# A change to a kernel

A Trainium2 kernel in raw Bass. Each change is traced through the code before it is run; then its result is given, and at the end why.

## The inputs

From the reference program:

~~~python
D_MODEL = 1024
BATCH = 1
SEQ = 1024
DEPTH = 2
N_EVEN = (DEPTH + 1) // 2
N_ODD = DEPTH // 2
HEAD_DIM = 64
ATTN_HEADS = D_MODEL // (2 * HEAD_DIM)
ATTN_KV_HEADS = max(1, ATTN_HEADS // 4)
WINDOW = 128
ATTN_BLOCK = 128
SSM_D_INNER = D_MODEL // 2
SSM_HEAD_DIM = 64
SSM_HEADS = SSM_D_INNER // SSM_HEAD_DIM
SSM_GROUPS = 2
SSM_D_STATE = 128
SSM_CONV = 4
SSM_CHUNK = 128
SSM_CONV_CH = SSM_D_INNER + 2 * SSM_GROUPS * SSM_D_STATE
Q_COLS = ATTN_HEADS * HEAD_DIM
KV_COLS = ATTN_KV_HEADS * HEAD_DIM
MIX_WIDTH = Q_COLS + SSM_D_INNER
IN_COLS = Q_COLS + 2 * KV_COLS + SSM_D_INNER + SSM_CONV_CH + SSM_HEADS
CONV_CH = D_MODEL
CONV_KERNEL = 31
MOE_GROUPS = 4
MOE_EXPERTS_PER_GROUP = 8
MOE_EXPERTS = MOE_GROUPS * MOE_EXPERTS_PER_GROUP
MOE_TOP_K = 2
EXPERT_FF = D_MODEL // 2
MOE_BLOCK = 128
RMS_EPS = 1e-6
LN_EPS = 1e-5
kernel_name = 'hybrid_swa_ssd_conformer_hmoe'
~~~

The reference program's inputs, by name, type and shape:

~~~text
x: float32 [1, 1024, 1024]
mix_norm_g: float32 [1, 1024]
w_in: float32 [1, 1024, 2312]
q_norm_g: float32 [1, 64]
k_norm_g: float32 [1, 64]
attn_sinks: float32 [1, 8]
ssm_conv_w: float32 [1, 4, 1024]
ssm_conv_b: float32 [1, 1024]
ssm_dt_bias: float32 [1, 8]
ssm_a_log: float32 [1, 8]
ssm_d: float32 [1, 8]
ssm_out_norm_g: float32 [1, 512]
w_out: float32 [1, 1024, 1024]
conv_norm_g: float32 [1, 1024]
conv_w_pw1: float32 [1, 1024, 2048]
conv_b_pw1: float32 [1, 2048]
conv_w_dw: float32 [1, 31, 1024]
conv_b_dw: float32 [1, 1024]
conv_ln_g: float32 [1, 1024]
conv_ln_b: float32 [1, 1024]
conv_w_pw2: float32 [1, 1024, 1024]
conv_b_pw2: float32 [1, 1024]
moe_norm_g: float32 [2, 1024]
moe_w_group: float32 [2, 1024, 4]
moe_b_group: float32 [2, 4]
moe_w_expert: float32 [2, 1024, 32]
moe_b_expert: float32 [2, 4, 8]
moe_w_gate_up: float32 [2, 32, 1024, 1024]
moe_w_down: float32 [2, 32, 512, 1024]
~~~

## The kernel

This version passes the check below. Parts that the changes do not touch are left out, as marked.

~~~python
from contextlib import ExitStack
import math
import numpy as np
import concourse.bass as bass
import concourse.mybir as mybir
from concourse.alu_op_type import AluOpType as ALU
F32 = mybir.dt.float32
I32 = mybir.dt.int32
BF16 = mybir.dt.bfloat16
ACT = mybir.ActivationFunctionType
AX = mybir.AxisListType
P = 128
D = 1024
T = 1024
NT = T // P
KD = D // P
DH = 64
# ... lines 18 to 26 left out
TAPS = 31
HALO = TAPS - 1
CT = D // P
NG, EG = 4, 8
# ... lines 31 to 33 left out
NR = NG + NE
# ... lines 35 to 43 left out
LOGITS_EARLY = (0, 3)
# ... lines 45 to 54 left out
    def __init__(self, eng, sem, per=None):
        self.eng, self.sem, self.per, self.base, self.n = eng, sem, per, 0, 0
# ... lines 57 to 59 left out
        self.base, self.n = turn * self.per, 0
# ... lines 61 to 95 left out
            self.ident = sb("ident", [P, P])
# ... lines 97 to 99 left out
            self.ps = ctx.enter_context(nc.psum_tensor("ps", [P, 8, 512], F32))
# ... lines 101 to 108 left out
            self.w_router = [sb("w_router", [P, KD, NR])] * 2
# ... lines 110 to 112 left out
            self.m_ss, self.m_rstd = sb("m_ss", [P, NT]), sb("m_rstd", [P, NT])
            self.early_gu = sb("early_gu", [P, CT * (HALO + T)])
            self.early_wd = sb("early_wd", [P, KF * D])
            self.c_rows = sb("c_rows", [P, D // 2])
# ... lines 117 to 130 left out
def load_router(k, sp, n):
    I = k.i
# ... lines 133 to 139 left out
def mixer(k):
    nc, x, ident, upper, ones, mhalf, ps = k.nc, k.x, k.ident, k.upper, k.ones, k.mhalf, k.ps
    I = k.i
    G_IN, CONV_B, CONV_W, G_SSM, G_QK, ROWS = 0, 1, 2, 6, 7, 8
    with ExitStack() as ctx:
        sb = lambda name, shape, dt=F32: ctx.enter_context(nc.sbuf_tensor(name, shape, dt))
        sem = semaphores(nc, ctx)
# ... lines 147 to 150 left out
        par = sb("m_par", [P, KD, ROWS])
# ... lines 152 to 157 left out
        rstd = sb("rstd", [P, NT])
        hn = sb("hn", [P, D])
        hT = hn[:, :].rearrange("p (k t) -> p k t", k=KD)
# ... lines 161 to 202 left out
        yT = sb("m_yT", [P, KD, P])
# ... lines 204 to 217 left out
        pv_out, y_out, yT_ready, x_added = sem("pv_out"), sem("y_out"), sem("yT_ready"), sem("x_added")
# ... lines 219 to 229 left out
        tile_squared, tile_rstd = sem("tile_squared"), sem("tile_rstd")
# ... lines 231 to 476 left out
        def _(dve):
            def normalise(c, p):
                dve.tensor_scalar(hn[:, :].unsqueeze(1), x[:, at(c), :], rstd[:, at(c)], None, ALU.mult).then_inc(hn_ready, 1)
            def hT_evacuate(c, p):
                dve.wait_ge(hn_turned, c + 1)
                for half in range(2):
                    dve.tensor_tensor(hT[:, 4 * half:4 * half + 4, :], ps[:, TR + half, :].rearrange("p (k t) -> p k t", k=4),
                                      par[:, 4 * half:4 * half + 4, G_IN:G_IN + 1].to_broadcast([P, 4, P]), ALU.mult).then_inc(hT_ready, 1)
# ... lines 485 to 495 left out
            def convolve(c, p, half):
                dve.wait_ge(x0_out if half == 0 else x1_out, c + 1)
                tiles = range(4 * half, 4 * half + 4)
                for j in range(SCONV):
                    for t in tiles:
                        src, w = cb[:, t, j:j + P], par[:, t, CONV_W + j:CONV_W + j + 1]
                        if j == 0:
                            ins = dve.tensor_scalar(cv[:, t, :], src, w, par[:, t, CONV_B:CONV_B + 1], ALU.mult, ALU.add)
                        else:
                            ins = dve.scalar_tensor_tensor(out=cv[:, t, :], in0=src, scalar=w, in1=cv[:, t, :], op0=ALU.mult, op1=ALU.add)
                        ins.then_inc(conv_done, 1)
                    if j < SCONV - 1:
                        dve.wait_ge(conv_done, 32 * c + 16 * half + 4 * (j + 1))
# ... lines 509 to 556 left out
            def add_to_x(c):
                for half, bank in enumerate(out_banks(c)):
                    dve.wait_ge(o_done, 2 * c + half + 1)
                    dve.tensor_tensor(x[:, at(c), 512 * half:512 * half + 512], ps[:, bank:bank + 1, :],
                                      x[:, at(c), 512 * half:512 * half + 512], ALU.add).then_inc(x_added, 1)
# ... lines 562 to 803 left out
def moe(k, layer):
    nc, x, ident, upper, ones, mhalf, ps, I = k.nc, k.x, k.ident, k.upper, k.ones, k.mhalf, k.ps, k.i
    PAD = 1 << 16
    EARLY = LOGITS_EARLY[layer]
    w_router, b_router, g_moe, gates = k.w_router[layer], k.b_router[layer], k.g_moe[layer], k.gates
# ... lines 809 to 814 left out
    with ExitStack() as ctx:
        sb = lambda name, shape, dt=F32: ctx.enter_context(nc.sbuf_tensor(f"{name}{layer}", shape, dt))
        sem = semaphores(nc, ctx, str(layer))
# ... lines 818 to 837 left out
        ss, rstd = k.m_ss, k.m_rstd
# ... lines 839 to 856 left out
        M = early([P, 2, NT, NE], 1)
# ... lines 858 to 909 left out
        zeroed = sem("zeroed")
# ... lines 911 to 926 left out
        GATE, UP, DOWN = 2, 3, 4
# ... lines 928 to 1117 left out
        def _(pe):
# ... lines 1119 to 1124 left out
            def route(i):
                pe.wait_ge(x_copied, 2 * (i - EARLY) + 2)
                for j in range(KD):
                    mm = pe.matmul(ps[:, LOGITS, i * NR:(i + 1) * NR], xT[:, i % 2, j, :], w_router[:, j, :], start=(j == 0), stop=(j == KD - 1))
                mm.then_inc(routed, 1)
# ... lines 1130 to 1222 left out
        def _(dve):
# ... lines 1224 to 1252 left out
            for j in range(2):
# ... lines 1254 to 1258 left out
                ins = tt(M[:, j, :, :].rearrange("p i (g e) -> p i g e", g=NG), go[:].unsqueeze(3).to_broadcast([P, NT, NG, EG]),
                         met[:].unsqueeze(2).to_broadcast([P, NT, NG, EG]), ALU.mult)
                if j == 0:
                    ins.then_inc(dve_link, 1)
# ... lines 1263 to 1268 left out
            tt(ex[:], top[1][:], top[0][:], ALU.subtract).then_inc(ex_in, 1)
# ... lines 1270 to 1276 left out
            dve.wait_ge(dve_link, link.base + link.n)
# ... lines 1278 to 1281 left out
            for j in range(2):
                tt(R[:, NT * j:NT * j + NT, :], pos_row[:, :].unsqueeze(1).to_broadcast([P, NT, P]),
                   rank_sel[:, NT * j:NT * j + NT].unsqueeze(2).to_broadcast([P, NT, P]), ALU.is_equal).then_inc(rows_ready, 1)
# ... lines 1285 to 1298 left out
            for half in range(2):
                dve.tensor_copy(tabT_rows[:].rearrange("p b (g h t) -> p h b g t", h=2, t=TB // 2)[:, half, :, :, :],
                                ps[:, TABLE, half * P // 2:(half + 1) * P // 2].rearrange("p (b t) -> p b t", t=TB // 2).unsqueeze(2)
                                .to_broadcast([P, P // TB, 4, TB // 2])).then_inc(tab_ready, 1)
# ... lines 1303 to 1311 left out
            link(tt(cmp[:], eid[:, :].unsqueeze(2).to_broadcast([P, NE, NE]), place[:, :].unsqueeze(1).to_broadcast([P, NE, NE]), ALU.is_equal))
            dve.wait_ge(spread, 2)
            row_index(ps[:, TOTALS, FIXED:NE], FIXED, NE)
            link(tt(cmp[:], cmp[:], eid[:, :].unsqueeze(1).to_broadcast([P, NE, NE]), ALU.mult))
# ... lines 1316 to 1320 left out
            def xT_evacuate(p, tokens, out):
                for half in range(2):
                    tt(xT[:, p, 4 * half:4 * half + 4, 0:tokens], ps[:, TRN + half, :].rearrange("p (k t) -> p k t", k=4)[:, :, 0:tokens],
                       g_exp[:, 4 * half:4 * half + 4].unsqueeze(2).to_broadcast([P, 4, tokens]), ALU.mult).then_inc(out, 1)
# ... lines 1325 to 1344 left out
            def count_overflow():
# ... lines 1346 to 1352 left out
                link(tt(excess[:], counts, cap_e[:], ALU.subtract))
                link(ts(extra[:], excess[:], 0.0, None, ALU.is_gt))
                for j in range(1, T // P):
                    link(stt(out=extra[:], in0=excess[:], scalar=float(j * P), in1=extra[:], op0=ALU.is_gt, op1=ALU.add))
            def place_overflow():
                link(dve.tensor_tensor_scan(incl[:], one_row[:], extra[:], 0.0, ALU.mult, ALU.add))
                link(dve.tensor_copy(n_over[:], incl[:, NE - 1:NE]))
                link(tt(cmp[:], incl[:].unsqueeze(1).to_broadcast([P, MAX_OVER, NE]), eid[:].unsqueeze(2).to_broadcast([P, MAX_OVER, NE]), ALU.is_le))
# ... lines 1361 to 1363 left out
                link(tt(shift[:], incl[:], extra[:], ALU.subtract))
                link(stt(out=shift[:], in0=shift[:], scalar=float(P), in1=cap_e[:], op0=ALU.mult, op1=ALU.subtract))
# ... lines 1366 to 1389 left out
            def over(j):
                dve.wait_ge(o_idx, j * 16 + 16)
                ts(over_h[:], over_slot[:], float(T), float(-T), ALU.is_ge, ALU.mult).then_inc(o_index, 1)
# ... lines 1393 to 1406 left out
C_GAIN, C_BA, C_BG, C_BDW, C_LNG, C_LNB, C_ROWS = TAPS, TAPS + 1, TAPS + 2, TAPS + 3, TAPS + 4, TAPS + 5, TAPS + 6
def load_conformer_rows(k, sp):
    I = k.i
    for at0, name, n in ((0, "conv_w_dw", TAPS), (C_GAIN, "conv_norm_g", 1), (C_BA, "conv_b_pw1", 2),
                         (C_BDW, "conv_b_dw", 1), (C_LNG, "conv_ln_g", 1), (C_LNB, "conv_ln_b", 1)):
        src = I[name][0] if n == TAPS else I[name].rearrange("a (n d) -> (a n) d", d=D)
        for half in range(2):
# ... lines 1414 to 1482 stand in the diff
        def _(sp):
# ... lines 1484 to 1504 stand in the diff
            def turn_x(i):
                pe.wait_ge(scale_ready, i + 1)
                if i >= 2:
                    pe.wait_ge(hT_low, i - 1)
                    pe.wait_ge(hT_high, 4 * (i - 1))
                for j in range(KD):
# ... lines 1511 to 1544 stand in the diff
                    mm = pe.transpose(ps[:, TURN1 + j // 4, (j % 4) * P:(j % 4 + 1) * P], conv[:, j, i * P:(i + 1) * P], ident[:])
                mm.then_inc(turned1, 1)
            def turn_back(i):
# ... lines 1548 to 1570 stand in the diff
            pe.wait_ge(hT_low, HT)
            pe.wait_ge(hT_high, 4 * HT)
            project_gate(0)
# ... lines 1574 to 1637 stand in the diff
            def square(i):
                act.wait_ge(x_sum, 2 * i + 2)
                if i:
                    act.wait_ge(squared, i)
                act.activation(junk, x[:, i, :], ACT.Square, accum_out=ss[:, i:i + 1]).then_inc(squared, 1)
            def spread(i):
# ... lines 1644 to 1677 stand in the diff
                    act.wait_ge(turned2, i - 1)
                un = un_of(i)
                for half in range(2):
                    act.activation(un[:, 2 * half:2 * half + 2, :], ps[:, TURN1 + half, :].rearrange("p (a t) -> p a t", a=2), ACT.Identity,
                                   bias=nb[:, i:i + 1], scale=rs[:, i:i + 1]).then_inc(un_ready, 1)
            def silu(i):
                act.wait_ge(turned2, i + 1)
                if i >= 2:
                    act.wait_ge(pw2_done, 2 * i - 2)
                yT = yT_of(i)
# ... lines 1688 to 1737 stand in the diff
                pool.tensor_tensor(rstd[:, i:i + 1], ss[:, i:i + 1], mhalf[:, 0:1], ALU.pow).then_inc(rstd_ready, 1)
            pool.wait_ge(turned, NT)
            for i in range(NT):
                pool.dma_start(x[:, i, :], I["conv_b_pw2"][0, :].partition_broadcast(P), accum_op=ALU.add).then_inc(biased, 16)
            def layer_norm_row(i):
                pool.wait_ge(mv_ready, i + 1)
                link(pool.tensor_scalar(rs[:, i:i + 1], mv[:, i, 1:2], LN_EPS, None, ALU.add))
# ... lines 1745 to 1765 stand in the diff
            pool.tensor_tensor(k.m_rstd[:, 0:SQUARED_EARLY], k.m_ss[:, 0:SQUARED_EARLY], mhalf[:, 0:SQUARED_EARLY], ALU.pow).then_inc(tile_rstd, 1)
        @block.vector
        def _(dve):
            def combine(i):
                dve.wait_ge(y_loaded[i], 32)
                for j, rows_of in enumerate((y0, y1)):
                    if j:
                        dve.wait_ge(x_sum, 2 * i + 1)
                    dve.scalar_tensor_tensor(out=x[:, i, :], in0=rows_of[:, i, :], scalar=k.gates[:, j, i:i + 1], in1=x[:, i, :],
# ... lines 1775 to 1788 stand in the diff
                    dve.bn_stats(stats[:, i, half, :], ps[:, TURN1 + half, :]).then_inc(stats_ready, 1)
                dve.wait_ge(stats_ready, 2 * i + 2)
                dve.bn_aggr(mv[:, i, :], stats[:, i, :, :]).then_inc(mv_ready, 1)
# ... lines 1792 to 1854 stand in the diff
          "moe_norm_g", "moe_w_group", "moe_b_group", "moe_w_expert", "moe_b_expert", "moe_w_gate_up",
          "moe_w_down"]
def kernel(**inputs):
# ... lines 1858 to 1865 left out
    out = nc.dram_tensor("out", (1, T, D), F32, kind="ExternalOutput").ap()
# ... lines 1867 to 1869 left out
~~~

## The check

Each version is built for the chip and then run in the instruction-level simulator with its race detector on. The run must end, and the outputs must be finite and agree with the reference within bounds. A version can fail by a data race, a semaphore race, a deadlock, NaN or inf, wrong values, a read of memory that it has not written, or a refusal by the build. The simulator fills memory that was never written with NaN and refuses most reads of bytes that still belong to an earlier tile.

## Change 1, to the kernel above

~~~diff
--- before.py
+++ after.py
@@ -1414,69 +1414,81 @@
             sp.dma_start(k.c_rows[C_ROWS * half + at0:C_ROWS * half + at0 + n, :], src[:, D // 2 * half:D // 2 * half + D // 2]).then_inc(k.rows_loaded, 16)
 def conformer(k):
     nc, x, ident, mhalf, ps, I = k.nc, k.x, k.ident, k.mhalf, k.ps, k.i
-    PE_TAPS = (4, 2)
-    PE_TAPS_ADDED = (4, 1)
-    ADDED = 3
     HALF = T // 2
     HT = NT // 2
-    UNITS = 2 * CT
-    added_units = [unit for unit in range(UNITS) if unit % CT != CT - 1]
-    pe_taps = lambda unit: (PE_TAPS_ADDED if unit in added_units else PE_TAPS)[unit // CT]
-    added_taps = lambda unit: ADDED if unit in added_units else 0
-    dve_taps = lambda unit: TAPS - pe_taps(unit) - added_taps(unit)
-    added_before = lambda unit, p: sum(ADDED for n, u in enumerate(added_units) if n % 2 == p and u < unit)
-    steps_to = lambda unit: sum(dve_taps(n) + 1 for n in range(unit))
+    HS = 15
+    STREAM = T // 2
+    PAIRS = 16
+    SPLIT = (0, 1, CT - 1)
+    UNIT_AT = ([(0, 0), (1, 0)] + [(c, h) for c in range(2, CT - 1) for h in range(2)]
+               + [(CT - 1, 0), (CT - 1, 1), (0, 1), (1, 1)])
+    UNITS = len(UNIT_AT)
+    PIECES = ([(0, 0, STREAM // 2), (1, 0, STREAM // 2)] + [(c, 0, STREAM) for c in range(2, CT - 1)]
+              + [(CT - 1, 0, STREAM // 2), (CT - 1, STREAM // 2, STREAM), (0, STREAM // 2, STREAM), (1, STREAM // 2, STREAM)])
+    FIRST_HALF_PIECES = CT
+    NP = len(PIECES)
+    ADDED_OF = {n: 4 if PIECES[n][2] - PIECES[n][1] == STREAM else 3 for n in range(NP) if n not in (FIRST_HALF_PIECES - 1, NP - 1)}
+    ADDED = max(ADDED_OF.values())
+    added_taps = lambda n: ADDED_OF.get(n, 0)
+    added_pieces = sorted(ADDED_OF)
+    added_before = lambda n: sum(added_taps(m) for m in range(n))
+    units_for = lambda n: 1 + max(i for i, (c, h) in enumerate(UNIT_AT) if c == PIECES[n][0] and STREAM // 2 * h < PIECES[n][2])
+    steps = lambda n: 2 + PAIRS + 1 + (PAIRS - 1 - added_taps(n) - 1) + (PAIRS - added_taps(n) - 1)
+    steps_to = lambda n: sum(steps(m) for m in range(n))
+    visit_of = [sum(UNIT_AT[i][0] != UNIT_AT[i - 1][0] for i in range(1, n + 1)) for n in range(UNITS)]
+    VISITS = visit_of[-1] + 1
+    channels_of = [UNIT_AT[visit_of.index(v)][0] for v in range(VISITS)]
+    units_to = [max(n for n in range(UNITS) if visit_of[n] == v) + 1 for v in range(VISITS)]
     with ExitStack() as ctx:
         sb = lambda name, shape, dt=F32: ctx.enter_context(nc.sbuf_tensor(name, shape, dt))
         sem = semaphores(nc, ctx)
         w_pw2 = sb("w_pw2", [P, KD, D])
         conv = sb("conv", [P, CT, T])
         hT = sb("c_hT", [P, KD, T])
-        u = k.early_gu[:, :].rearrange("p (c t) -> p c t", c=CT)
+        u = k.early_gu[:, 0:2 * CT * (HS + STREAM)].rearrange("p (s c t) -> p s c t", s=2, c=CT)
         wa, wg = (k.early_wd[:, 2 * KD * P * n:2 * KD * P * (n + 1)].rearrange("p (a k n) -> p a k n", a=2, k=KD) for n in range(2))
         par = sb("par", [P, CT, C_ROWS])
+        gs = sb("gs", [P, CT, PAIRS])
         ss, rstd = sb("c_ss", [P, NT]), sb("c_rstd", [P, NT])
         sig = sb("sig", [P, 2, HALF])
-        diag = sb("diag", [P, 2, max(PE_TAPS), P])
-        prod = sb("prod", [P, 2, ADDED, HALF])
-        acc = sb("acc", [P, 2, HALF])
+        prod = sb("prod", [P, ADDED, T])
+        acc = sb("acc", [P, 2, STREAM])
+        dd = sb("dd", [P, 2, HS + STREAM])
         stats, mv = sb("stats", [P, NT, 2, 6]), sb("mv", [P, NT, 2])
         rs, nb = sb("rs", [P, NT]), sb("nb", [P, NT])
-        scale = prod[:, 0, 0, 0:2 * P].rearrange("p (a t) -> p a t", a=2)
+        scale = prod[:, 0, 0:2 * P].rearrange("p (a t) -> p a t", a=2)
         y0, y1 = conv, w_pw2
         y_rows = k.ybuf.rearrange("(j p n) d -> j p n d", j=2, n=NT)
         tile_squared, tile_rstd = sem("c_tile_squared"), sem("c_tile_rstd")
         un_of = lambda i: hT[:, 4 * (i % 2):4 * (i % 2) + 4, 256:512]
         yT_of = lambda i: hT[:, :, P * (i % 2):P * (i % 2) + P]
+        by_stream = lambda ap: ap.rearrange("p (s t) -> p s t", s=2)
+        in_turn = lambda ap: ap.rearrange("p (t s) -> p s t", s=2)
+        hT_tile = lambda j, i: by_stream(hT[:, j, HALF * (i // HT):HALF * (i // HT) + HALF])[:, :, P // 2 * (i % HT):P // 2 * (i % HT) + P // 2]
         rows_turned, par_ready, x_sum, squared, rstd_ready, scale_ready = (sem(n) for n in (
             "rows_turned", "par_ready", "c_x_sum", "c_squared", "c_rstd_ready", "c_scale_ready"))
         y_loaded = [sem(f"c_y_loaded{i}_") for i in range(NT)]
         turned, hT_low, hT_high, pool_link = sem("c_turned"), sem("hT_low"), sem("hT_high"), sem("c_pool_link")
         w_loaded = [sem("w_loaded0_"), sem("w_loaded1_")]
-        pw2_loaded, zeroed = sem("pw2_loaded"), sem("c_zeroed")
+        pw2_loaded, zeroed, gs_ready = sem("pw2_loaded"), sem("c_zeroed"), sem("gs_ready")
         gate_done, lin_done, sig_ready, gated = sem("gate_done"), sem("lin_done"), sem("sig_ready"), sem("gated")
-        tapped, diag_ready, pe_tapped, conv_ready = sem("tapped"), sem("diag_ready"), sem("pe_tapped"), sem("conv_ready")
-        prod_ready, added = sem("prod_ready"), [sem("added0_"), sem("added1_")]
+        tapped, conv_ready = sem("tapped"), sem("conv_ready")
+        prod_ready, added = sem("prod_ready"), sem("added")
         turned1, stats_ready, mv_ready, nb_ready = sem("turned1"), sem("stats_ready"), sem("mv_ready"), sem("nb_ready")
         un_ready, biased, turned2, yT_ready, pw2_done, x_added = (sem(n) for n in (
             "un_ready", "biased", "turned2", "c_yT_ready", "pw2_done", "c_x_added"))
         r_scaled, r_turned, r_copied, r_done, r_kept = sem("r_scaled"), sem("r_turned"), sem("r_copied"), sem("r_done"), sem("r_kept")
         EARLY = LOGITS_EARLY[1]
         w_router, g_moe = k.w_router[1], k.g_moe[1]
-        rT = [sig[:, :, :].rearrange("p a (k t) -> p (a k) t", t=P), diag[:, :, :, :].rearrange("p a n t -> p (a n) t"),
+        rT = [sig[:, :, :].rearrange("p a (k t) -> p (a k) t", t=P), prod[:, 0, :].rearrange("p (k t) -> p k t", t=P),
               acc[:, :, :].rearrange("p a (k t) -> p (a k) t", t=P)]
-        R_BANK = (0, 1, 2)
-        R_LOGITS = 3
         block = ctx.enter_context(nc.Block())
-        GATE, LIN, TAP, TURN1, TURN2 = 0, 1, 3, 4, 6
-        TURN_CONV_IN = {9: 0, 10: 1, 12: 2, 14: 3}
-        NORMALISE_IN = {9: 0, 11: 1, 13: 2, 15: 3}
-        TURN_BACK_IN = {10: 0, 12: 1, 14: 2}
-        PROJECT_BACK_IN = {10: (0, 0), 11: (0, 1), 12: (1, 0), 13: (1, 1), 14: (2, 0), 15: (2, 1)}
-        pw2_bank = lambda i: TURN2 if i < HT else 2 * (i % 2)
-        def load_w(sp, unit):
+        GATE, LIN, TURN1, TURN2 = 0, 1, 4, 6
+        BACK, R_TURN, R_LOGITS = 0, 2, 3
+        PARAM = 3
+        def load_w(sp, v):
             w = I["conv_w_pw1"].rearrange("a (k p) n -> p (a k) n", p=P)
-            c, p = unit % CT, unit % 2
+            c, p = channels_of[v], v % 2
             sp.dma_start(wg[:, p, :, :], w[:, :, D + c * P:D + c * P + P]).then_inc(w_loaded[p], 16)
             sp.dma_start(wa[:, p, :, :], w[:, :, c * P:c * P + P]).then_inc(w_loaded[p], 16)
         @block.sync
@@ -1484,21 +1496,20 @@
             for i in range(NT):
                 sp.dma_start(y0[:, i, :], y_rows[0, :, i, :]).then_inc(y_loaded[i], 16)
                 sp.dma_start(y1[:, i, :], y_rows[1, :, i, :]).then_inc(y_loaded[i], 16)
-                if i == 2:
+                if i == HT - 1:
                     load_w(sp, 0)
             load_w(sp, 1)
             sp.wait_ge(x_sum, 2 * NT)
             sp.dma_start(w_pw2[:, :, :], I["conv_w_pw2"].rearrange("a (k p) n -> p (a k) n", p=P)).then_inc(pw2_loaded, 16)
-            for unit in range(2, UNITS):
-                sp.wait_ge(lin_done, unit - 1)
-                load_w(sp, unit)
-                if unit == CT:
+            for v in range(2, VISITS):
+                sp.wait_ge(lin_done, units_to[v - 2])
+                load_w(sp, v)
+                if v == CT // 2:
                     load_router(k, sp, 1)
             sp.wait_ge(lin_done, UNITS)
             load_first_down(k, sp, 1)
-            sp.wait_ge(prod_ready, ADDED * len(added_units))
-            sp.wait_ge(pe_tapped, UNITS)
-            sp.wait_ge(conv_ready, UNITS)
+            sp.wait_ge(prod_ready, 2 * added_before(NP))
+            sp.wait_ge(conv_ready, 2 * NP)
             load_first_gate_up(k, sp, 1)
         @block.tensor
         def _(pe):
@@ -1511,34 +1522,25 @@
                     mm = pe.matmul(ps[:, TURN1 + 2 * (i % 2) + j // 4, (j % 4) * P:(j % 4 + 1) * P], x[:, i, j * P:(j + 1) * P], scale[:, i % 2, :],
                                    start=True, stop=True)
                 mm.then_inc(turned, 1)
-            def project_gate(unit):
-                tokens = slice(HALF * (unit // CT), HALF * (unit // CT) + HALF)
-                pe.wait_ge(w_loaded[unit % 2], 32 * (unit // 2 + 1))
-                if unit:
-                    pe.wait_ge(sig_ready, unit)
+            def project_gate(n):
+                h, p = UNIT_AT[n][1], visit_of[n] % 2
+                pe.wait_ge(w_loaded[p], 32 * (visit_of[n] // 2 + 1))
+                if n:
+                    pe.wait_ge(sig_ready, n)
                 for j in range(KD):
-                    mm = pe.matmul(ps[:, GATE, :], wg[:, unit % 2, j, :], hT[:, j, tokens], start=(j == 0), stop=(j == KD - 1))
+                    mm = pe.matmul(ps[:, GATE, :], wg[:, p, j, :], hT[:, j, HALF * h:HALF * h + HALF], start=(j == 0), stop=(j == KD - 1))
                 mm.then_inc(gate_done, 1)
-            def project_lin(unit):
-                tokens = slice(HALF * (unit // CT), HALF * (unit // CT) + HALF)
-                if unit >= 2:
-                    pe.wait_ge(gated, unit - 1)
+            def project_lin(n):
+                h, p = UNIT_AT[n][1], visit_of[n] % 2
+                if n >= 2:
+                    pe.wait_ge(gated, n - 1)
                 for j in range(KD):
-                    mm = pe.matmul(ps[:, LIN + unit % 2, :], wa[:, unit % 2, j, :], hT[:, j, tokens], start=(j == 0), stop=(j == KD - 1))
+                    mm = pe.matmul(ps[:, LIN + n % 2, :], wa[:, p, j, :], hT[:, j, HALF * h:HALF * h + HALF], start=(j == 0), stop=(j == KD - 1))
                 mm.then_inc(lin_done, 1)
-            def convolve(unit):
-                pe.wait_ge(gated, unit + 1)
-                pe.wait_ge(diag_ready, unit + 1)
-                if unit:
-                    pe.wait_ge(conv_ready, unit)
-                for n in range(pe_taps(unit)):
-                    j = dve_taps(unit) + n + HALF * (unit // CT)
-                    mm = pe.matmul(ps[:, TAP, :], diag[:, unit % 2, n, :], u[:, unit % CT, j:j + HALF], start=(n == 0), stop=(n == pe_taps(unit) - 1))
-                mm.then_inc(pe_tapped, 1)
             def turn_conv(i):
-                pe.wait_ge(conv_ready, CT * (i // HT + 1))
-                for p in range(2):
-                    pe.wait_ge(added[p], 16 * added_before(CT * (i // HT + 1), p))
+                pieces = FIRST_HALF_PIECES if i < HT else NP
+                pe.wait_ge(conv_ready, 2 * pieces)
+                pe.wait_ge(added, 16 * added_before(pieces))
                 if i:
                     pe.wait_ge(un_ready, 2 * i)
                 for j in range(CT):
@@ -1548,23 +1550,39 @@
                 pe.wait_ge(un_ready, 2 * i + 2)
                 if i:
                     pe.wait_ge(yT_ready, CT * i)
-                if 0 < i <= HT:
-                    pe.wait_ge(x_added, 2 * i)
                 un = un_of(i)
                 for j in range(CT):
                     mm = pe.transpose(ps[:, TURN2 + j // 4, (j % 4) * P:(j % 4 + 1) * P], un[:, j // 2, (j % 2) * P:(j % 2 + 1) * P], ident[:])
                 mm.then_inc(turned2, 1)
             def project_back(i, half):
                 pe.wait_ge(yT_ready, CT * i + CT)
-                if i >= HT + 2:
-                    pe.wait_ge(x_added, 2 * i - 2)
+                if i:
+                    pe.wait_ge(x_added, 2 * i - 1 + half)
                 yT = yT_of(i)
                 for j in range(CT):
-                    mm = pe.matmul(ps[:, pw2_bank(i) + half, :], yT[:, j, :], w_pw2[:, j, 512 * half:512 * half + 512], start=(j == 0), stop=(j == CT - 1))
+                    mm = pe.matmul(ps[:, BACK + half, :], yT[:, j, :], w_pw2[:, j, 512 * half:512 * half + 512], start=(j == 0), stop=(j == CT - 1))
                 mm.then_inc(pw2_done, 1)
+            def turn_rows(t, half):
+                n = 2 * t + half
+                if n == 0:
+                    pe.wait_ge(gated, UNITS)
+                else:
+                    pe.wait_ge(r_copied, n)
+                if half == 0:
+                    pe.wait_ge(x_added, 2 * t + 2)
+                for j in range(4):
+                    mm = pe.transpose(ps[:, R_TURN, j * P:(j + 1) * P], x[:, t, (4 * half + j) * P:(4 * half + j + 1) * P], ident[:])
+                mm.then_inc(r_turned, 1)
+            def route(t):
+                if t == 0:
+                    pe.wait_ge(r_scaled, 1)
+                pe.wait_ge(r_copied, 2 * t + 2)
+                for j in range(KD):
+                    mm = pe.matmul(ps[:, R_LOGITS, t * NR:(t + 1) * NR], rT[t][:, j, :], w_router[:, j, :], start=(j == 0), stop=(j == KD - 1))
+                mm.then_inc(r_done, 1)
             pe.wait_ge(k.rows_loaded, 16 * 6 * 2)
             for j in range(CT // 2):
-                mm = pe.transpose(ps[:, TAP, j * 2 * C_ROWS:(j + 1) * 2 * C_ROWS], k.c_rows[0:2 * C_ROWS, j * P:(j + 1) * P], ident[0:2 * C_ROWS, 0:2 * C_ROWS])
+                mm = pe.transpose(ps[:, PARAM, j * 2 * C_ROWS:(j + 1) * 2 * C_ROWS], k.c_rows[0:2 * C_ROWS, j * P:(j + 1) * P], ident[0:2 * C_ROWS, 0:2 * C_ROWS])
             mm.then_inc(rows_turned, 1)
             for i in range(HT + 1):
                 turn_x(i)
@@ -1574,64 +1592,38 @@
             project_lin(0)
             for i in range(HT + 1, NT):
                 turn_x(i)
-            for unit in range(1, UNITS):
-                if unit == CT:
+            for n in range(1, UNITS):
+                if n == UNIT_AT.index((2, 1)):
                     pe.wait_ge(hT_low, NT)
                     pe.wait_ge(hT_high, 4 * NT)
-                project_gate(unit)
-                project_lin(unit)
-                if unit in TURN_BACK_IN:
-                    turn_back(TURN_BACK_IN[unit])
-                convolve(unit - 1)
-                if unit in PROJECT_BACK_IN:
-                    pe.wait_ge(pw2_loaded, 16)
-                    project_back(*PROJECT_BACK_IN[unit])
-                if unit in TURN_CONV_IN:
-                    turn_conv(TURN_CONV_IN[unit])
-            def turn_rows(i):
-                for half in range(2):
-                    n = 2 * i + half
-                    if n >= 3:
-                        pe.wait_ge(r_copied, n - 2)
-                    for j in range(4):
-                        mm = pe.transpose(ps[:, R_BANK[n % 3], j * P:(j + 1) * P], x[:, i, (4 * half + j) * P:(4 * half + j + 1) * P], ident[:])
-                    mm.then_inc(r_turned, 1)
-            def route(i):
-                pe.wait_ge(r_copied, 2 * i + 2)
-                for j in range(KD):
-                    mm = pe.matmul(ps[:, R_LOGITS, i * NR:(i + 1) * NR], rT[i][:, j, :], w_router[:, j, :], start=(j == 0), stop=(j == KD - 1))
-                mm.then_inc(r_done, 1)
-            turn_back(3)
-            convolve(UNITS - 1)
-            project_back(3, 0)
-            project_back(3, 1)
-            pe.wait_ge(x_added, 2 * EARLY)
+                project_gate(n)
+                project_lin(n)
+            turn_conv(0)
+            turn_back(0)
+            pe.wait_ge(pw2_loaded, 16)
             pe.wait_ge(sig_ready, UNITS)
-            turn_rows(0)
-            turn_rows(1)
-            turn_conv(HT)
-            pe.wait_ge(r_scaled, 1)
-            route(0)
-            route(1)
-            turn_rows(2)
-            turn_back(HT)
-            for i in range(HT, NT):
-                if i + 1 < NT:
+            pe.wait_ge(gated, UNITS - 1)
+            for i in range(NT):
+                if i + 1 < NT and i + 1 != HT:
                     turn_conv(i + 1)
-                if i == HT:
-                    route(2)
-                    pe.wait_ge(r_copied, 2 * EARLY)
-                if i == HT + 1:
-                    pe.wait_ge(r_kept, 1)
                 project_back(i, 0)
-                if i + 1 < NT:
+                if 1 <= i <= EARLY:
+                    turn_rows(i - 1, 0)
+                if 2 <= i <= EARLY + 1:
+                    route(i - 2)
+                if i + 1 < NT and i + 1 != HT:
                     turn_back(i + 1)
                 project_back(i, 1)
+                if 1 <= i <= EARLY:
+                    turn_rows(i - 1, 1)
+                if i + 1 == HT:
+                    turn_conv(HT)
+                    turn_back(HT)
         @block.scalar
         def _(act):
             junk = sig[:, :, :].rearrange("p a t -> p (a t)")
             act.wait_ge(rows_turned, 1)
-            turned_rows = ps[:, TAP, 0:CT * C_ROWS].rearrange("p (j h n) -> p h j n", h=2, n=C_ROWS)
+            turned_rows = ps[:, PARAM, 0:CT * C_ROWS].rearrange("p (j h n) -> p h j n", h=2, n=C_ROWS)
             for half in range(2):
                 act.activation(par[:, CT // 2 * half:CT // 2 * half + CT // 2, :], turned_rows[:, half, :, :], ACT.Copy).then_inc(par_ready, 1)
             act.wait_ge(par_ready, 2)
@@ -1644,34 +1636,28 @@
                 act.wait_ge(rstd_ready, i + 1)
                 if i >= 2:
                     act.wait_ge(turned, i - 1)
-                act.activation(scale[:, i % 2, :], ident[:], ACT.Copy, scale=rstd[:, i:i + 1]).then_inc(scale_ready, 1)
+                act.activation(by_stream(scale[:, i % 2, :]), in_turn(ident[:]), ACT.Copy, scale=rstd[:, i:i + 1]).then_inc(scale_ready, 1)
             def hT_evacuate(i):
                 act.wait_ge(turned, i + 1)
                 for j in range(4, KD):
-                    act.activation(hT[:, j, i * P:(i + 1) * P], ps[:, TURN1 + 2 * (i % 2) + 1, (j - 4) * P:(j - 3) * P], ACT.Copy,
+                    act.activation(hT_tile(j, i), by_stream(ps[:, TURN1 + 2 * (i % 2) + 1, (j - 4) * P:(j - 3) * P]), ACT.Copy,
                                    scale=par[:, j, C_GAIN:C_GAIN + 1]).then_inc(hT_high, 1)
-            def spread_taps(unit):
-                if unit >= 2:
-                    act.wait_ge(pe_tapped, unit - 1)
-                for n in range(pe_taps(unit)):
-                    j = dve_taps(unit) + n
-                    ins = act.activation(diag[:, unit % 2, n, :], ident[:], ACT.Copy, scale=par[:, unit % CT, j:j + 1])
-                ins.then_inc(diag_ready, 1)
-            def products(unit):
-                p = added_units.index(unit) % 2
-                act.wait_ge(gated, unit + 1)
-                if added_before(unit, p):
-                    act.wait_ge(added[p], 16 * added_before(unit, p))
-                at0 = HALF * (unit // CT)
-                for n in range(ADDED):
-                    j = TAPS - ADDED + n
-                    act.activation(prod[:, p, n, :], u[:, unit % CT, j + at0:j + at0 + HALF], ACT.Copy,
-                                   scale=par[:, unit % CT, j:j + 1]).then_inc(prod_ready, 1)
-            def sigmoid(unit):
-                act.wait_ge(gate_done, unit + 1)
-                if unit >= 2:
-                    act.wait_ge(gated, unit - 1)
-                act.activation(sig[:, unit % 2, :], ps[:, GATE, :], ACT.Sigmoid, bias=par[:, unit % CT, C_BG:C_BG + 1]).then_inc(sig_ready, 1)
+            def products(n):
+                c, k0, k1 = PIECES[n]
+                act.wait_ge(tapped, steps_to(n) + 2)
+                if added_before(n):
+                    act.wait_ge(added, 16 * added_before(n))
+                for m in range(added_taps(n)):
+                    q = PAIRS - 1 - m
+                    for s in range(2):
+                        act.activation(in_turn(prod[:, m, 0:2 * (k1 - k0)])[:, s, :], dd[:, s, q + k0:q + k1], ACT.Copy,
+                                       scale=par[:, c, 2 * q - 1 + s:2 * q + s]).then_inc(prod_ready, 1)
+            def sigmoid(n):
+                act.wait_ge(gate_done, n + 1)
+                if n >= 2:
+                    act.wait_ge(gated, n - 1)
+                c = UNIT_AT[n][0]
+                act.activation(sig[:, n % 2, :], ps[:, GATE, :], ACT.Sigmoid, bias=par[:, c, C_BG:C_BG + 1]).then_inc(sig_ready, 1)
             def normalise(i):
                 act.wait_ge(nb_ready, i + 1)
                 if i >= 2:
@@ -1688,50 +1674,42 @@
                 for j in range(CT):
                     act.activation(yT[:, j, :], ps[:, TURN2 + j // 4, (j % 4) * P:(j % 4 + 1) * P], ACT.Silu,
                                    bias=par[:, j, C_LNB:C_LNB + 1], scale=par[:, j, C_LNG:C_LNG + 1]).then_inc(yT_ready, 1)
+            PRODUCTS_BEHIND = {1: (0,), 3: (1,), 5: (2,), 7: (3,), 9: (4,), 11: (5,), 13: (6,)}
             for i in range(NT):
                 square(i)
                 if i >= 1:
                     spread(i - 1)
                 if i >= 2:
                     hT_evacuate(i - 2)
-                if i == HT + 2:
-                    spread_taps(0)
             spread(NT - 1)
             act.wait_ge(squared, NT)
             sigmoid(0)
             hT_evacuate(NT - 2)
             hT_evacuate(NT - 1)
-            for unit in range(1, UNITS):
-                spread_taps(unit)
-                sigmoid(unit)
-                if unit - 1 in added_units:
-                    products(unit - 1)
-                if unit in TURN_BACK_IN:
-                    silu(TURN_BACK_IN[unit])
-                if unit in NORMALISE_IN:
-                    normalise(NORMALISE_IN[unit])
-            silu(3)
-            act.wait_ge(gated, UNITS)
-            act.wait_ge(pe_tapped, UNITS)
-            for n in range(4):
-                act.wait_ge(r_turned, n + 1)
-                act.activation(rT[n // 2][:, 4 * (n % 2):4 * (n % 2) + 4, :].rearrange("p k t -> p (k t)"), ps[:, R_BANK[n % 3], :], ACT.Copy).then_inc(r_copied, 1)
-            SQUARES_BEHIND = {HT: (0, 1), HT + 1: (2, 3), HT + 2: (4,), HT + 3: (5,)}
-            for p in range(2):
-                act.wait_ge(added[p], 16 * added_before(UNITS, p))
-            for i in range(HT, NT):
+            for n in range(1, UNITS):
+                sigmoid(n)
+                for piece in PRODUCTS_BEHIND.get(n, ()):
+                    products(piece)
+            normalise(0)
+            silu(0)
+            products(FIRST_HALF_PIECES)
+            normalise(1)
+            silu(1)
+            products(FIRST_HALF_PIECES + 1)
+            act.wait_ge(added, 16 * added_before(NP))
+            for i in range(2, NT):
                 normalise(i)
                 silu(i)
-                for t in SQUARES_BEHIND[i]:
-                    act.wait_ge(x_added, 2 * t + 2)
-                    if t:
-                        act.wait_ge(tile_squared, t)
-                    act.activation(prod[:, 1, 0:2, :].rearrange("p a t -> p (a t)"), x[:, t, :], ACT.Square,
-                                   accum_out=k.m_ss[:, t:t + 1]).then_inc(tile_squared, 1)
+                act.wait_ge(x_added, 2 * (i - 2) + 2)
+                if i > 2:
+                    act.wait_ge(tile_squared, i - 2)
+                act.activation(prod[:, 1, :], x[:, i - 2, :], ACT.Square,
+                               accum_out=k.m_ss[:, i - 2:i - 1]).then_inc(tile_squared, 1)
         @block.gpsimd
         def _(pool):
             link = Link(pool, pool_link)
-            pool.memset(u[:, :, 0:HALO], 0.0).then_inc(zeroed, 1)
+            pool.memset(u[:, :, :, 0:HS], 0.0).then_inc(zeroed, 1)
+            pool.memset(dd[:, :, 0:HS], 0.0).then_inc(zeroed, 1)
             for i in range(NT):
                 pool.wait_ge(squared, i + 1)
                 link(pool.tensor_scalar(ss[:, i:i + 1], ss[:, i:i + 1], 1.0 / D, RMS_EPS, ALU.mult, ALU.add))
@@ -1745,21 +1723,21 @@
                 link(pool.tensor_tensor(rs[:, i:i + 1], rs[:, i:i + 1], mhalf[:, 0:1], ALU.pow))
                 link(pool.tensor_tensor(nb[:, i:i + 1], mv[:, i, 0:1], rs[:, i:i + 1], ALU.mult))
                 pool.tensor_scalar(nb[:, i:i + 1], nb[:, i:i + 1], -1.0, None, ALU.mult).then_inc(nb_ready, 1)
-            ROWS_AT = {(8, 0): 0, (9, 2): 1, (11, 2): 2, (13, 2): 3}
-            for k_, unit in enumerate(added_units):
-                c, p, at0 = unit % CT, k_ % 2, HALF * (unit // CT)
-                for n in range(ADDED):
-                    if (unit, n) in ROWS_AT:
-                        layer_norm_row(ROWS_AT[unit, n])
-                    if n == 0:
-                        pool.wait_ge(prod_ready, ADDED * (k_ + 1))
-                        pool.wait_ge(conv_ready, unit + 1)
+            ROWS_AT = {(FIRST_HALF_PIECES, 0): 0, (FIRST_HALF_PIECES, 2): 1, (FIRST_HALF_PIECES + 1, 0): 2}
+            for n in added_pieces:
+                c, k0, k1 = PIECES[n]
+                for m in range(added_taps(n)):
+                    if (n, m) in ROWS_AT:
+                        layer_norm_row(ROWS_AT[n, m])
+                    if m == 0:
+                        pool.wait_ge(prod_ready, 2 * added_before(n + 1))
+                        pool.wait_ge(conv_ready, 2 * n + 2)
                     else:
-                        pool.wait_ge(added[p], 16 * (added_before(unit, p) + n))
-                    pool.dma_start(conv[:, c, at0:at0 + HALF], prod[:, p, n, :], accum_op=ALU.add).then_inc(added[p], 16)
+                        pool.wait_ge(added, 16 * (added_before(n) + m))
+                    pool.dma_start(conv[:, c, 2 * k0:2 * k1], prod[:, m, 0:2 * (k1 - k0)], accum_op=ALU.add).then_inc(added, 16)
             pool.wait_ge(k.router_loaded, 16 * 6 * 2)
             pool.tensor_tensor(w_router[:, :, :], w_router[:, :, :], g_moe[:, :].unsqueeze(2).to_broadcast([P, KD, NR]), ALU.mult).then_inc(r_scaled, 1)
-            for i in range(HT, NT):
+            for i in range(len(ROWS_AT), NT):
                 layer_norm_row(i)
             pool.wait_ge(tile_squared, SQUARED_EARLY)
             link(pool.tensor_scalar(k.m_ss[:, 0:SQUARED_EARLY], k.m_ss[:, 0:SQUARED_EARLY], 1.0 / D, RMS_EPS, ALU.mult, ALU.add))
@@ -1775,14 +1753,16 @@
                                              op0=ALU.mult, op1=ALU.add).then_inc(x_sum, 1)
             def hT_evacuate(i):
                 dve.wait_ge(turned, i + 1)
-                dve.tensor_tensor(hT[:, 0:4, i * P:(i + 1) * P], ps[:, TURN1 + 2 * (i % 2), :].rearrange("p (k t) -> p k t", k=4),
-                                  par[:, 0:4, C_GAIN:C_GAIN + 1].to_broadcast([P, 4, P]), ALU.mult).then_inc(hT_low, 1)
-            def gate(unit):
-                at0 = HALO + HALF * (unit // CT)
-                dve.wait_ge(lin_done, unit + 1)
-                dve.wait_ge(sig_ready, unit + 1)
-                dve.scalar_tensor_tensor(out=u[:, unit % CT, at0:at0 + HALF], in0=ps[:, LIN + unit % 2, :], scalar=par[:, unit % CT, C_BA:C_BA + 1],
-                                         in1=sig[:, unit % 2, :], op0=ALU.add, op1=ALU.mult).then_inc(gated, 1)
+                dve.tensor_tensor(hT[:, 0:4, HALF * (i // HT):HALF * (i // HT) + HALF].rearrange("p j (s t) -> p j s t", s=2)[:, :, :, P // 2 * (i % HT):P // 2 * (i % HT) + P // 2],
+                                  ps[:, TURN1 + 2 * (i % 2), :].rearrange("p (j s t) -> p j s t", j=4, s=2),
+                                  par[:, 0:4, C_GAIN:C_GAIN + 1].unsqueeze(3).to_broadcast([P, 4, 2, P // 2]), ALU.mult).then_inc(hT_low, 1)
+            def gate(n):
+                c, h = UNIT_AT[n]
+                at0 = HS + STREAM // 2 * h
+                dve.wait_ge(lin_done, n + 1)
+                dve.wait_ge(sig_ready, n + 1)
+                dve.scalar_tensor_tensor(out=u[:, :, c, at0:at0 + STREAM // 2], in0=by_stream(ps[:, LIN + n % 2, :]), scalar=par[:, c, C_BA:C_BA + 1],
+                                         in1=by_stream(sig[:, n % 2, :]), op0=ALU.add, op1=ALU.mult).then_inc(gated, 1)
             def statistics(i):
                 dve.wait_ge(turned1, i + 1)
                 for half in range(2):
@@ -1792,63 +1772,97 @@
             def add_to_x(i, half):
                 dve.wait_ge(biased, 16 * NT)
                 dve.wait_ge(pw2_done, 2 * i + half + 1)
-                dve.tensor_tensor(x[:, i, 512 * half:512 * half + 512], ps[:, pw2_bank(i) + half, :],
+                dve.tensor_tensor(x[:, i, 512 * half:512 * half + 512], ps[:, BACK + half, :],
                                   x[:, i, 512 * half:512 * half + 512], ALU.add).then_inc(x_added, 1)
-            STATS_AT = {(8, 12): 0, (10, 6): 1, (12, 6): 2, (14, 6): 3}
-            ADD_AT = {(10, 9): (0, 0), (10, 24): (0, 1), (12, 9): (1, 0), (12, 24): (1, 1), (14, 9): (2, 0), (14, 24): (2, 1),
-                      (15, 18): (3, 0), (15, 28): (3, 1)}
-            def convolve(unit):
-                c, at0 = unit % CT, HALF * (unit // CT)
-                dve.wait_ge(gated, unit + 1)
-                if unit:
-                    dve.wait_ge(conv_ready, unit)
-                for j in range(dve_taps(unit)):
-                    src, w = u[:, c, j + at0:j + at0 + HALF], par[:, c, j:j + 1]
-                    if j >= 2:
-                        dve.wait_ge(tapped, steps_to(unit) + j - 1)
-                        ins = dve.scalar_tensor_tensor(out=acc[:, j % 2, :], in0=src, scalar=w, in1=acc[:, j % 2, :], op0=ALU.mult, op1=ALU.add)
-                    elif j == 0:
-                        ins = dve.tensor_scalar(acc[:, 0, :], src, w, par[:, c, C_BDW:C_BDW + 1], ALU.mult, ALU.add)
+            def keep_rows(t, half):
+                n = 2 * t + half
+                dve.wait_ge(r_turned, n + 1)
+                dve.tensor_copy(rT[t][:, 4 * half:4 * half + 4, :].rearrange("p k t -> p (k t)"), ps[:, R_TURN, :]).then_inc(r_copied, 1)
+            GATE_AT = {(1, 30): 2, (2, 12): 4, (2, 34): 5, (3, 12): 6, (3, 34): 7, (4, 12): 8, (4, 34): 9, (5, 12): 10, (5, 34): 11,
+                       (6, 12): 12, (6, 34): 13, (7, 20): 14, (8, 8): 15}
+            STATS_AT = {(8, 4): 0, (8, 38): 1, (9, 40): 2, (10, 36): 3}
+            ADD_AT = {(9, 16): (0, 0), (9, 34): (0, 1), (10, 8): (1, 0), (10, 28): (1, 1)}
+            def between(n, step):
+                if (n, step) in GATE_AT:
+                    gate(GATE_AT[n, step])
+                if (n, step) in STATS_AT:
+                    statistics(STATS_AT[n, step])
+                if (n, step) in ADD_AT:
+                    add_to_x(*ADD_AT[n, step])
+            def convolve(n):
+                c, k0, k1 = PIECES[n]
+                base, width = steps_to(n), k1 - k0
+                even, odd = u[:, 0, c, :], u[:, 1, c, :]
+                sums, out = [acc[:, p, 0:width] for p in range(2)], [in_turn(conv[:, c, 2 * k0:2 * k1])[:, s, :] for s in range(2)]
+                dve.wait_ge(gated, units_for(n))
+                if n:
+                    dve.wait_ge(conv_ready, 2 * n)
+                    dve.wait_ge(prod_ready, 2 * added_before(n))
+                low, high = max(HS, k0), HS + k1
+                dve.tensor_tensor(dd[:, 0, low:high], odd[:, low - 1:high - 1], even[:, low:high], ALU.subtract).then_inc(tapped, 1)
+                dve.tensor_tensor(dd[:, 1, low:high], odd[:, low:high], even[:, low:high], ALU.subtract).then_inc(tapped, 1)
+                for q in range(PAIRS):
+                    src, w = even[:, q + k0:q + k1], gs[:, c, q:q + 1]
+                    if q == 0:
+                        ins = dve.tensor_scalar(sums[0], src, w, par[:, c, C_BDW:C_BDW + 1], ALU.mult, ALU.add)
+                    elif q == 1:
+                        ins = dve.tensor_scalar(sums[1], src, w, None, ALU.mult)
                     else:
-                        ins = dve.tensor_scalar(acc[:, 1, :], src, w, None, ALU.mult)
+                        dve.wait_ge(tapped, base + 2 + q - 1)
+                        ins = dve.scalar_tensor_tensor(out=sums[q % 2], in0=src, scalar=w, in1=sums[q % 2], op0=ALU.mult, op1=ALU.add)
                     ins.then_inc(tapped, 1)
-                    if unit == 0 and j in (6, 12):
-                        hT_evacuate(NT - 2 + (j == 12))
-                    if j == 20 and unit + 1 < UNITS:
-                        gate(unit + 1)
-                    if (unit, j) in STATS_AT:
-                        statistics(STATS_AT[unit, j])
-                    if (unit, j) in ADD_AT:
-                        add_to_x(*ADD_AT[unit, j])
-                dve.wait_ge(tapped, steps_to(unit) + dve_taps(unit))
-                dve.tensor_tensor(acc[:, 0, :], acc[:, 0, :], acc[:, 1, :], ALU.add).then_inc(tapped, 1)
-                dve.wait_ge(pe_tapped, unit + 1)
-                dve.wait_ge(tapped, steps_to(unit + 1))
-                dve.tensor_tensor(conv[:, c, at0:at0 + HALF], ps[:, TAP, :], acc[:, 0, :], ALU.add).then_inc(conv_ready, 1)
+                    between(n, 2 + q)
+                dve.wait_ge(tapped, base + 2 + PAIRS)
+                dve.tensor_tensor(sums[0], sums[0], sums[1], ALU.add).then_inc(tapped, 1)
+                taps = [PAIRS - 1 - added_taps(n), PAIRS - added_taps(n)]
+                step = 2 + PAIRS + 1
+                for r in range(taps[1]):
+                    for s in range(2):
+                        if r < taps[s]:
+                            q = r + 1 - s
+                            dve.wait_ge(tapped, base + 2 + PAIRS + 1 + (2 * r + s - 1 - (r == taps[0]) if r else 0))
+                            ins = dve.scalar_tensor_tensor(out=out[s], in0=dd[:, s, q + k0:q + k1], scalar=par[:, c, 2 * q - 1 + s:2 * q + s],
+                                                           in1=out[s] if r else sums[0], op0=ALU.mult, op1=ALU.add)
+                            ins.then_inc(conv_ready if r == taps[s] - 1 else tapped, 1)
+                            step += 1
+                            between(n, step - 1)
             for i in range(NT):
                 combine(i)
                 if i == 1:
                     dve.wait_ge(par_ready, 2)
+                    pairs = par[:, :, 1:TAPS].rearrange("p c (q a) -> p c q a", a=2)
+                    dve.tensor_copy(gs[:, :, 0:1], par[:, :, 0:1]).then_inc(gs_ready, 1)
+                    dve.tensor_tensor(gs[:, :, 1:PAIRS], pairs[:, :, :, 0], pairs[:, :, :, 1], ALU.add).then_inc(gs_ready, 1)
                 if i >= 3:
                     hT_evacuate(i - 3)
             hT_evacuate(NT - 3)
-            dve.wait_ge(zeroed, 1)
+            dve.wait_ge(zeroed, 2)
+            dve.wait_ge(gs_ready, 2)
             gate(0)
-            for unit in range(UNITS):
-                convolve(unit)
-            statistics(HT)
-            for n in range(4, 2 * EARLY):
-                dve.wait_ge(r_turned, n + 1)
-                dve.wait_ge(r_copied, n)
-                dve.tensor_copy(rT[n // 2][:, 4 * (n % 2):4 * (n % 2) + 4, :].rearrange("p k t -> p (k t)"), ps[:, R_BANK[n % 3], :]).then_inc(r_copied, 1)
-            for i in range(HT, NT):
-                if i + 1 < NT:
+            hT_evacuate(NT - 2)
+            hT_evacuate(NT - 1)
+            convolve(0)
+            gate(1)
+            convolve(1)
+            gate(3)
+            for n in range(2, NP):
+                convolve(n)
+            keep_rows(0, 0)
+            keep_rows(0, 1)
+            for i in range(2, NT):
+                if i > 2 and i + 1 < NT and i + 1 != HT:
                     statistics(i + 1)
-                if i == HT:
+                add_to_x(i, 0)
+                if i <= EARLY:
+                    keep_rows(i - 1, 0)
+                add_to_x(i, 1)
+                if i <= EARLY:
+                    keep_rows(i - 1, 1)
+                if i + 1 == HT:
+                    statistics(HT)
+                if i == EARLY + 2:
                     dve.wait_ge(r_done, EARLY)
                     dve.tensor_copy(k.logits[:, 0:EARLY, :].rearrange("p i n -> p (i n)"), ps[:, R_LOGITS, 0:EARLY * NR]).then_inc(r_kept, 1)
-                for half in range(2):
-                    add_to_x(i, half)
 INPUTS = ["x", "mix_norm_g", "w_in", "q_norm_g", "k_norm_g", "attn_sinks", "ssm_conv_w", "ssm_conv_b",
           "ssm_dt_bias", "ssm_a_log", "ssm_d", "ssm_out_norm_g", "w_out", "conv_norm_g", "conv_w_pw1",
           "conv_b_pw1", "conv_w_dw", "conv_b_dw", "conv_ln_g", "conv_ln_b", "conv_w_pw2", "conv_b_pw2",
~~~

### Trace

1. Hunks in order.
 - Constants: `UNIT_AT` (16 units), `PIECES` (11), `ADDED_OF`, `visit_of`, `units_to`, `steps` replace the tap tables.
 - Buffers: `u` is re-viewed as two streams; `gs` and `dd` are new; `diag` goes; `prod` becomes `[P, 4, 1024]`; `rT[1]` moves into `prod[:, 0]`.
 - Semaphores and banks: `gs_ready` is new, `added` is single, `diag_ready` and `pe_tapped` go. BACK is 0/1, R_TURN 2, R_LOGITS and PARAM 3.
 - sync: weights load per visit, and the tail waits change.
 - tensor: `convolve` goes, `turn_rows(t, half)` and `route` are interleaved with `project_back`.
 - scalar: permuted `scale`, `products` from `dd`; the copies into `rT` go.
 - gpsimd: two memsets, `ROWS_AT`, accumulating DMAs per piece.
 - vector: `gate`, `convolve`, `keep_rows` and the tables `GATE_AT`, `STATS_AT`, `ADD_AT`.

2. Constants. Pieces 0 and 1 are (0,0,256) and (1,0,256); 2 to 6 are full width; 7 is (7,0,256); 8, 9, 10 are (7,256,512), (0,256,512), (1,256,512). Added taps: 3, 3, 4×5, 0, 3, 3, 0, so 32. `units_for` gives 1, 2, 4, 6, 8, 10, 12, 13, 14, 15, 16. `LOGITS_EARLY[1]` makes EARLY 3.

3. Is the arithmetic right? With `even[k+15]` = token 2k, even output k needs w[2q]·even[k+q] + w[2q-1]·odd[k+q-1]. That equals gs[q]·even[k+q] + w[2q-1]·dd0[k+q], with dd0[i] = odd[i-1]-even[i]. The odd output uses w[2q]·dd1[k+q] for q = 0..15. The column `2 * q - 1 + s` matches both. DVE takes q = r+1-s and the products take q = 15-m, with no overlap and no gap. The pads of `u` and `dd` are zeroed and `dve.wait_ge(zeroed, 2)` precedes `gate(0)`. Values hold.

4. Does the token order agree? `scale` column 64s+t is identity column 2t+s, so a turned tile holds evens then odds, and `hT_tile` puts them at stride 256. `gate` reads by stream, and `conv` is written through `in_turn`, back to natural order. Agreed.

5. Space. Growth is gs 512 + dd 4216 + prod 4096 - diag 4096 = 4728 bytes. New conformer tensors: 98304 + par 1184 + gs 512 + sig 4096 + prod 16384 + acc 4096 + dd 4216 + small 576 = 129368. Outside them are early_gu 33728, early_wd 16384, c_rows 2048, w_router 1152, ident 512, m_ss/m_rstd 64, and x 32768 by its use: 216024. That passes 208 KiB (212992), the approximate usable size on the Trainium skill's SBUF page. The earlier version has 211296 by the same sum, before `upper`, `mhalf`, `gates` and `g_moe`, and it builds. Some of those allocations are left out, so the builder's real bound cannot be fixed here. A refusal stays possible, not shown.

6. `tapped` counts. Two dd steps, then q = 0 makes base+3; q = 2 waits `base + 2 + q - 1` = base+3, its predecessor in the same accumulator. The sum makes base+19. At r = 1, s = 0 the wait is base+20, satisfied by r = 0, s = 0. At r = taps[0], the wait is base+19+2r-1, and exactly taps[0]-1 + taps[0] increments precede it. Counts close, and `steps` equals the total.

7. Could gates stall? `convolve(2)` waits gated 4: gates 0, 1, 2 at (1,30), 3 before it. `sigmoid(5)` needs gated 4, then `products(2)` waits for the dd of piece 2. Gate 5 at (2,34) needs sig_ready 6, issued before those products. The same pattern runs to gate 15 at (8,8). `convolve(7)` needs prod_ready 52, met by `products(6)` behind `sigmoid(13)`. No stall.

8. Weights: `load_w(2)` waits lin_done 1, since visit 0 is unit 0; the last, v = 9, waits units_to[7] = 14. Each slot is free. The `early_gu` reload waits conv_ready 22 and prod_ready 64, past all reads of `u`.

9. Banks: before `project_back(0, 0)` come sig_ready 16 and gated 15, which free bank 0 and bank 1 (unit 14). Unit 15 is in bank 2, and `turn_rows(0, 0)` waits `gated, UNITS`. Closed.

10. Now PE against DVE across the tail. PE runs turn_conv(0), turn_back(0), then at i = 0: turn_conv(1), project_back(0,0), turn_back(1), project_back(0,1). DVE meets statistics(0) at (8,4) and statistics(1) at (8,38), needing turned1 1 and 2: available. Pool row 1 at (8,2) follows mv_ready 2, so un_ready 4 comes and turn_back(1) goes. The adds (9,16) and (9,34) give x_added 2. None blocks.

11. i = 1 on PE: turn_conv(2) raises turned1 to 3, then project_back(1,0), turn_rows(0,0) (x_added 2 is met), turn_back(2), project_back(1,1), and then `turn_rows(i - 1, 1)`, which is turn_rows(0, 1). Statistics(2) at (9,40) is served, pool adds piece 9, normalise(2) runs, and turn_back(2) goes. The adds at (10,8) and (10,28) are met as well.

12. What does turn_rows(0, 1) wait for? n = 1 takes `pe.wait_ge(r_copied, n)`, so r_copied 1. The ACT copies that incremented it are deleted; the only incrementer left is `keep_rows`. Its first call, `keep_rows(0, 0)`, is on DVE after `for n in range(2, NP): convolve(n)`, so after all of `convolve(10)`.

13. Can `convolve(10)` finish? It has added_taps 0, taps = [15, 16], so steps 19 to 49 are visited, and (10, 36) fires `statistics(3)`. That does `dve.wait_ge(turned1, 4)`. The fourth `turned1` is turn_conv(3), issued by PE at i = 2 through `turn_conv(i + 1)`, after turn_rows(0, 1). So PE waits for r_copied 1, which sits behind DVE's wait for turned1 4, which sits behind PE's own wait. Each stream's waits stand in program order, and no other engine increments either semaphore. The cycle is closed on every schedule.

14. Could an earlier fault come first? `rT[0]` in `sig` is written only after the stall. `rT[1]` in `prod[:, 0]` likewise. The accumulating DMAs to one channel are chained by `added`, and each waits on conv_ready 2n+2. No race appears before the stall.

15. Weighing: the ring between PE at turn_rows(0, 1) and DVE at statistics(3) is certain. The SBUF sum is the only possible earlier stop, and it rests on unseen allocations and an approximate bound. The forecast is a hang in the conformer's tail.

Verdict before the run: it deadlocks (chance of passing: 4 in 100).

### Result

The version deadlocked.

~~~text
DeadlockException: Deadlock detected!
simulate(): machine quiescent with 37 timeline(s) still parked — deadlock:
  core 0 I-10705: parked on SemWait { wait: SyncWait { sync_type: semaphore, id: 170, ant_name: Some("conv_ready"), wait_mode: sem_ge_imm, wait_value: Some(22), wait_reg: None }, receive_overhead_ns: 0 }
  core 0 I-11211: parked on SemWait { wait: SyncWait { sync_type: semaphore, id: 155, ant_name: Some("r_copied"), wait_mode: sem_ge_imm, wait_value: Some(1), wait_reg: None }, receive_overhead_ns: 29 }
  core 0 I-11751: parked on SemWait { wait: SyncWait { sync_type: semaphore, id: 164, ant_name: Some("nb_ready"), wait_mode: sem_ge_imm, wait_value: Some(4), wait_reg: None }, receive_overhead_ns: 4 }
  core 0 I-11980: parked on SemWait { wait: SyncWait { sync_type: semaphore, id: 165, ant_name: Some("mv_ready"), wait_mode: sem_ge_imm, wait_value: Some(4), wait_reg: None }, receive_overhead_ns: 35 }
[cut]
~~~

## Trying a fix

Step 13 found it: `r_copied` 1 is PE's `turn_rows(0, 1)`; `mv_ready` 4, `nb_ready` 4 and `conv_ready` 22 all follow DVE parked in `statistics(3)` at (10, 36). `keep_rows(0, 0)` must precede that call, so it moves to step (10, 32).

~~~diff
--- before.py
+++ after.py
@@ -1783,4 +1783,5 @@
             STATS_AT = {(8, 4): 0, (8, 38): 1, (9, 40): 2, (10, 36): 3}
             ADD_AT = {(9, 16): (0, 0), (9, 34): (0, 1), (10, 8): (1, 0), (10, 28): (1, 1)}
+            KEEP_AT = {(10, 32): (0, 0)}
             def between(n, step):
                 if (n, step) in GATE_AT:
@@ -1790,4 +1791,6 @@
                 if (n, step) in ADD_AT:
                     add_to_x(*ADD_AT[n, step])
+                if (n, step) in KEEP_AT:
+                    keep_rows(*KEEP_AT[n, step])
             def convolve(n):
                 c, k0, k1 = PIECES[n]
@@ -1848,5 +1851,4 @@
             for n in range(2, NP):
                 convolve(n)
-            keep_rows(0, 0)
             keep_rows(0, 1)
             for i in range(2, NT):
~~~

At (10, 32), `r_turned` 1 needs only `x_added` 2 and `gated` 16, both already raised. The copy frees `turn_rows(0, 1)` and then `turn_conv(3)`, so `statistics(3)` is served. It writes `sig`, whose last gate was at (8, 8), and leaves `acc` and `dd` alone. Counts stay in order, and the later copies, adds and statistics close when traced. A race or wrong values in the tail that the stall hid remain the risk. Chance of passing: 85 in 100.

The patched version passed the check.

The run confirms that moving `keep_rows(0, 0)` alone opens the ring, with the second copy left in place; it does not confirm the patched version on a chip, where it was not run. It is a cure. DVE may now wait on `r_turned` inside piece 10. Moving `turn_rows(0, 1)` behind `turn_conv(3)` on PE would also break the ring. "needs only `x_added` 2 and `gated` 16" is false: PE must first pass `turn_conv(2)` and `project_back(1, 0)`, with `un_ready` 4 and `yT_ready` 16.

## Why change 1 failed

The rule comes from the code: each engine meets its waits in stream order, so an increment behind a wait cannot feed that wait. A chip would hang as well (not run). Before the change ACT made the first four copies. They waited on `gated` and `pe_tapped`, and so on much of DVE's work, but PE turned rows only after `project_back(3, 1)`. By then `turn_conv(0)` to `turn_conv(3)` had all been issued, so no `turned1` that `statistics(3)` needed stood behind a copy.

The trace in hindsight. Steps 10 to 13 decided it: they walked PE and DVE together through the tail, and step 12 noticed that the ACT copies had gone.

One false statement, in step 14: the accumulating DMAs, "each waits on conv_ready 2n+2". Only `m == 0` waits on `conv_ready`; the later ones wait on `added`. Ordering still holds through the chain.

Step 5's space doubt is settled: this version built and ran, and its sum rested partly on left-out allocations. The patched version keeps the same buffers and passed.

To carry over. When an instruction that raises a semaphore moves to another place or engine, or a wait on it moves, walk the streams together: check that the instruction stands before any wait in its own stream whose increment comes, directly or through other engines, only after a wait for that instruction.
